# A change to a kernel

A Trainium2 kernel in raw Bass. Each change is traced through the code before it is run; then its result is given, and at the end why.

## The inputs

From the reference program:

~~~python
D_MODEL = 1024
BATCH = 1
SEQ = 256
DEPTH = 1
N_HEADS = 8
HEAD_DIM = 64
ATTN_WIDTH = N_HEADS * HEAD_DIM
KV_RANK = 128
IDX_HEADS = 8
IDX_DIM = 64
TOPK_MAX = 256
Q_BLOCK = 128
CHUNK = 128
GMLP_GROUPS = 4
GMLP_GROUP_DIM = 128
GMLP_WIDTH = GMLP_GROUPS * GMLP_GROUP_DIM
NUM_BUCKETS = 32
MAX_DISTANCE = 128
N_GROUPS = 4
EXPERTS_PER_GROUP = 8
N_EXPERTS = N_GROUPS * EXPERTS_PER_GROUP
TOP_K_INNER = 2
D_FF_EXPERT = 256
EPS = 1e-6
IN_SIZES = (ATTN_WIDTH, KV_RANK, IDX_HEADS * IDX_DIM, IDX_DIM, IDX_HEADS, GMLP_WIDTH, GMLP_WIDTH, D_MODEL, D_MODEL)
IN_COLS = ATTN_WIDTH + KV_RANK + IDX_HEADS * IDX_DIM + IDX_DIM + IDX_HEADS + 2 * GMLP_WIDTH + 2 * D_MODEL
DEPTH_2 = 2
D_RG = D_MODEL
RG_HEADS = 8
RG_HEAD_DIM = D_RG // RG_HEADS
D_ML = D_MODEL
ML_HEADS = 4
ML_HEAD_DIM = D_ML // ML_HEADS
D_MIX = D_RG + D_ML
D_IN = 2 * D_RG + 3 * D_ML
CONV_WIDTH = 4
RG_C = 8.0
ML_CHUNK = 128
_drawn_inputs = setup_inputs
def setup_inputs(seed=0):
    out = dict(first_inputs(seed))
    for name, value in second_inputs(seed + 1).items():
        if name != "x":
            out[name + "_2"] = value
    return out
def setup_inputs(seed=0):
    import zlib
    import numpy as np
    out = dict(_drawn_inputs(seed))
    spreads = {}
    factors = {'kv_norm_g': 4.859,
     'ln_v_g': 8.0,
     'ln_v_b': 8.0,
     'b_spatial': 8.0,
     'norm2_g': 3.461,
     'router_group_b': 3.947,
     'router_expert_b': 3.647,
     'final_norm_g': 5.505,
     'norm_g_2': 8.0,
     'rg_conv_b_2': 6.334,
     'rg_w_a_2': 3.06,
     'rg_b_a_2': 8.0,
     'rg_b_x_2': 8.0,
     'ml_conv_b_2': 8.0,
     'ml_w_if_2': 8.0,
     'ml_norm_g_2': 8.0,
     'final_g_2': 2.854}
    for name, (base, spread) in spreads.items():
        noise = np.random.default_rng([zlib.crc32(name.encode()), seed]).standard_normal(out[name].shape)
        drawn = base * np.exp(spread * noise) if base else spread * noise
        out[name] = __import__('jax').numpy.asarray(drawn.astype(out[name].dtype))
    for name, factor in factors.items():
        out[name] = (out[name] * factor).astype(out[name].dtype)
    return out
~~~

## The kernel

This version passes the check below. Parts that the changes do not touch are left out, as marked.

~~~python
from contextlib import ExitStack
import numpy as np
import concourse.bass as bass
from concourse import mybir
F32 = mybir.dt.float32
ALU = mybir.AluOpType
ACT = mybir.ActivationFunctionType
AX = mybir.AxisListType
P = 128
T = 256
TT = T // P
D = 1024
KB = D // P
# ... lines 14 to 18 left out
EG, EPG = 4, 8
EXPERTS = EG * EPG
FF = 256
EPS = 1e-6
LAYERS = 2
MLH, MLD = 4, 256
TAPS = 4
PAD = TAPS - 1
XW = T + 4
VW = MLD + 1
CW = 256
RING = 6
SLOTS = 64
# ... lines 32 to 37 left out
V_NORM, V_ADA, V_RCW, V_MCW, V_RCB, V_BA, V_BX, V_LAM = 0, 8, 32, 64, 96, 104, 112, 120
LOG1P = [1.0 / k for k in (17, 15, 13, 11, 9, 7, 5, 3)]
class Banks:
    def __init__(self, banks, done, free):
        self.banks, self.done, self.free = banks, done, free
        self.put, self.got, self.names = 0, 0, {}
    def acquire(self, pe, name=None):
        n = self.put
        self.put += 1
        self.names[name] = n + 1
        if n >= len(self.banks):
            pe.wait_ge(self.free, n + 1 - len(self.banks))
        return self.banks[n % len(self.banks)]
# ... lines 51 to 55 left out
    def upto(self, name):
        return self.names[name]
# ... lines 58 to 66 left out
def build(nc, a, out):
    with ExitStack() as ctx:
        def sb(name, shape):
            return ctx.enter_context(nc.sbuf_tensor(name, shape, F32))
# ... lines 71 to 77 left out
        rxp = sb("rxp", [P, KB * XW])
        mxp = sb("mxp", [P, KB * XW])
        s0, s1, s2, s3, s4 = (sb(f"s{i}", [P, MLH * 2 * VW]) for i in range(5))
        z0, z1, s5, s6, s7 = (sb(n, [P, 2048]) for n in ("z0", "z1", "s5", "s6", "s7"))
        vaug_t = sb("vaug", [P, TT * MLH * VW])
        w4 = sb("w4", [P, 1024])
        gateB = sb("gateB", [P, D])
        oth_t = sb("oth", [P, 2048])
        ident = sb("ident", [P, P])
        anti = sb("anti", [P, P])
        later = sb("later", [P, P])
        ones = sb("ones", [1, P])
# ... lines 90 to 93 left out
        rowsL = sb("rowsL", [P, LAYERS, P])
        rowsM = sb("rowsM", [16, LAYERS, P])
        colL = sb("colL", [P, LAYERS, P])
        colM = sb("colM", [P, LAYERS, 16])
        small = sb("small", [P, 64])
        rt_b = sb("rt_b", [1, EG + EXPERTS])
# ... lines 100 to 106 stand in the diff
        hb = sb("hb", [P, LAYERS, 2 * KB])
        gnat = sb("gnat", [P, TT, 8])
        rsc = sb("rsc", [MLH, 4])
        cols = sb("cols", [P, 4, MLH])
        logit = sb("logit", [P, TT, EG + EXPERTS])
        comb = sb("comb", [P, TT, EXPERTS])
# ... lines 113 to 116 left out
        lneg, labs, lsp, ly, lt = (lam[:, i, :, :] for i in range(5))
        squares = s7[:, :].rearrange("p (t d) -> p t d", t=TT)
        xn = tmp[:, :].rearrange("p (t d) -> p t d", t=TT)
        qT = s0[:, 0:1024].rearrange("p (b t) -> p b t", b=4)
        qiT = s0[:, 1024:2048].rearrange("p (b t) -> p b t", b=4)
# ... lines 122 to 150 left out
        lnb = gateB[:, 512:1024]
        wsn = oth_t[:, 0:512].rearrange("p (g j) -> p g j", g=GROUPS)
        wsT = oth_t[:, 512:1024].rearrange("p (g j) -> p g j", g=GROUPS)
        bsp = rxp[0:1, 0:512]
        wi_w = mxp[:, 0:64].rearrange("p (k n) -> p k n", k=KB)
        rt_w = mxp[:, 64:64 + KB * (EG + EXPERTS)].rearrange("p (k n) -> p k n", k=KB)
# ... lines 157 to 160 left out
        hgT = z0[:, 0:KB * P].rearrange("p (b s) -> p b s", b=KB)
# ... lines 162 to 164 left out
        ye = z1[:, 0:D]
        combT = s7[:, 0:512].rearrange("p (q t) -> p q t", q=2)
        pick = mxp[:, 512:1024].rearrange("p (q t s) -> p q t s", q=2, t=TT)
# ... lines 168 to 174 stand in the diff
        gfin = gateB
        rxv = rxp[:, :].rearrange("p (b t) -> p b t", b=KB)
        mxv = mxp[:, :].rearrange("p (b t) -> p b t", b=KB)
        def v8(s):
            return s[:, 0:2048].rearrange("p (b t) -> p b t", b=KB)
        rxc, thr, thi, aa, tl = v8(s0), v8(s1), v8(s2), v8(s3), v8(s4)
        zr, zm = v8(z0), v8(z1)
        mc, mqT, mkT = v8(s5), v8(s6), v8(s7)
# ... lines 183 to 190 stand in the diff
        inter = tmp[:, 1032:1032 + 2 * VW].rearrange("p (b c) -> p b c", b=2)
        vaug = vaug_t[:, :].rearrange("p (t h c) -> p t h c", t=TT, h=MLH)
# ... lines 193 to 196 left out
        ymT = v8(s4)
# ... lines 198 to 202 left out
        A = Banks(psum[0:4], sem("a_done"), sem("a_free"))
# ... lines 204 to 207 left out
        S = {n: sem(n) for n in (
            "x_loaded", "rows_loaded", "small_loaded", "attn_loaded", "rel_loaded", "const_ready", "rowsL_loaded",
            "ssq_ready", "root_wanted", "root_ready", "xn_ready", "relrow_ready", "relrow_stored", "bias_loaded",
            "relu_used", "idx_ready", "idx_masked", "sel_ready", "mask_ready", "sc_ready", "p_ready",
            "prob_ready", "cT_wanted", "ws_masked", "vln_ready", "mg_ready", "cbc_ready", "csil_ready", "gate_b_loaded",
# ... lines 213 to 220 stand in the diff
        def cols_of(w, c, n=CW):
            return w[:, c:c + n].rearrange("(k p) c -> p k c", p=P)
        w_in = a["w_in"][0]
        chunks = []
        def add(*parts):
            chunks.append(parts)
        full = lambda t: t[:, :].rearrange("p (k c) -> p k c", k=KB)
        def colpart(lo, n):
# ... lines 229 to 254 stand in the diff
            addt((colpart(0, 128), a["rg_w_a_2"][l].rearrange("h d e -> d h e")),
                 (colpart(128, 128), a["rg_w_x_2"][l].rearrange("h d e -> d h e")))
            for c in (D, 2 * D):
                for j in range(4):
                    addt((full, cols_of(wi2, c + j * CW)))
            for n in ("ml_w_q_2", "ml_w_k_2", "ml_w_v_2"):
                addt((full, a[n][l].rearrange("h (k p) e -> p (h k) e", p=P)))
            for c in (3 * D, 4 * D):
                for j in range(4):
                    addt((full, cols_of(wi2, c + j * CW)))
            for j in range(4):
                for kh in range(2):
                    addt((full, cols_of(a["w_out_2"][l][kh * D:(kh + 1) * D, :], j * CW)))
        E0 = NB1
        L0 = NB1 + 3 * EXPERTS
        block = ctx.enter_context(nc.Block())
        nparts = [len(c) for c in chunks] + [1] * (3 * EXPERTS) + [len(c) for c in tail]
# ... lines 272 to 274 left out
            fill_value.append(filled[n % RING])
# ... lines 276 to 282 stand in the diff
                pe.wait_ge(slot_full[n % RING], fill_value[n])
                return ring[n % RING]
            def tr(dst, src, k=P):
                return pe.transpose(dst, src, ident[0:k, 0:k])
            def transpose_x(ready, tag):
                pe.wait_ge(S["xn_ready"], ready)
                for kb in range(KB):
                    b = B.acquire(pe, f"hT{tag}{kb}")
# ... lines 291 to 293 left out
            def projT(w, m, rhs, pool, name=None, nk=KB, k0=0):
                b = pool.acquire(pe, name)
                for kb in range(nk):
                    mm = pe.matmul(b[:, 0:T], w[:, (k0 + kb) * CW + m * P:(k0 + kb) * CW + (m + 1) * P], rhs[:, kb, :],
# ... lines 298 to 300 left out
            def used(pool=A, mm=None):
                if mm is None:
                    chunk_free.append((pool.done, pool.put))
                else:
# ... lines 305 to 310 stand in the diff
            tr(b[:, 0:25], rowsA[0:25, :], 25).then_inc(B.done, 1)
            pe.wait_ge(S["rel_loaded"], 32)
            b = B.acquire(pe, "relrow")
            pe.matmul(b[0:HEADS, :], relw, reltab, start=True, stop=True).then_inc(B.done, 1)
            pe.wait_ge(S["rowsL_loaded"], 16 * 20)
            for l in range(LAYERS):
                b = B.acquire(pe, f"colL{l}")
# ... lines 318 to 321 left out
            w = chunk()
            wv = full(w)
            for tt in range(TT):
                b = A.acquire(pe, f"ckv{tt}")
# ... lines 326 to 330 left out
            used()
            pe.wait_ge(S["small_loaded"], 16 * 5)
            b = A.acquire(pe, "wi")
# ... lines 334 to 338 left out
            for name in ("q", "qi"):
                for j in range(2):
                    w = chunk()
# ... lines 342 to 347 stand in the diff
                for h in range(HEADS):
                    o = (h % 2) * 64
                    b = A.acquire(pe, f"idx{tt}{h}")
                    pe.matmul(b[:, 0:ns], qiT[o:o + 64, h // 2, tt * P:(tt + 1) * P], kiT[o:o + 64, 0:ns],
                              start=True, stop=True).then_inc(A.done, 1)
            pe.wait_ge(S["ckv_ready"], 1)
            b = B.acquire(pe, "cT")
# ... lines 355 to 359 left out
            for m in range(4):
                b = A.acquire(pe, f"K{m}")
                pe.matmul(b[:, 0:T], wuk[:, m * P:(m + 1) * P], cT, start=True, stop=True).then_inc(A.done, 1)
            for tt in range(TT):
                b = A.acquire(pe, f"V{tt}")
                pe.matmul(b[:, :], cT[:, tt * P:(tt + 1) * P], wuv, start=True, stop=True).then_inc(A.done, 1)
            for j in range(2):
                w = chunk()
# ... lines 368 to 373 stand in the diff
                    b = A.acquire(pe, f"v{j}{tt}")
                    for kb in range(KB):
                        mm = pe.matmul(b[:, 0:CW], hT[:, kb, tt * P:(tt + 1) * P], w[:, kb, :],
# ... lines 377 to 382 stand in the diff
                mm = tr(b[:, g * P:(g + 1) * P], wsn[:, g, :])
# ... lines 384 to 386 left out
            def gate_job():
                if not gate_jobs:
                    return
                j, m = gate_jobs.pop(0)
                if m == 0:
                    gst["w"] = chunk()
# ... lines 393 to 398 stand in the diff
                    o = (h % 2) * 64
                    for tt in range(TT):
                        ns = (tt + 1) * P
                        b = B.acquire(pe, f"S{h}{tt}")
# ... lines 403 to 405 left out
                        pe.matmul(b[:, 0:ns], qT[o:o + 64, h // 2, tt * P:(tt + 1) * P], kvT[o:o + 64, h // 2, 0:ns],
                                  start=False, stop=True).then_inc(B.done, 1)
                gate_job()
                if h >= 1:
# ... lines 410 to 412 left out
                    b = A.acquire(pe, f"pT{g}")
# ... lines 414 to 427 left out
            pe.wait_ge(S["ln_loaded"], 48)
# ... lines 429 to 445 left out
            for j in range(4):
                w = full(chunk())
                for tt in range(TT):
                    b = B.acquire(pe, f"xo{j}{tt}")
                    for kb in range(KB):
                        mm = pe.matmul(b[:, 0:CW], mgT[:, kb, tt * P:(tt + 1) * P], w[:, kb, :],
                                       start=(kb == 0), stop=(kb == KB - 1))
                    mm.then_inc(B.done, 1)
                used(B)
            transpose_x(2, "B")
            pe.wait_ge(B.free, B.upto("hTB7"))
            b = B.acquire(pe, "router")
            NR = EG + EXPERTS
            for tt in range(TT):
                for kb in range(KB):
                    pe.matmul(b[:, tt * NR:(tt + 1) * NR], hT[:, kb, tt * P:(tt + 1) * P], rt_w[:, kb, :],
# ... lines 462 to 475 stand in the diff
            fullest = pe.value_load(most[0:1, 0:1], min_val=0, max_val=T)
            assert RING == 6
# ... lines 478 to 483 left out
            def gather(p, q, first=False):
                pe.wait_ge(S["slots_ready"], p * 8 + 8)
                for hf in range(2):
                    for kb in range(4):
                        for tt in range(TT):
                            c = (4 * hf + kb) * P
                            mm = pe.matmul(psum[hf][:, kb * P:(kb + 1) * P], xg[:, tt, c:c + P], pick[:, q, tt, :],
# ... lines 491 to 580 left out
            state["n"] = L0
            for p in range(PAIRS):
                for done, n in ((S["gate_done"], 1), (S["gu_done"], 1), (S["down_done"], 4)):
                    chunk_free.extend([(done, n * (2 * p + 1)), (done, n * (2 * p + 2))])
# ... lines 585 to 613 stand in the diff
                    w = chunk()
                    for m in range(2):
                        projT(w, m, hT, A, f"rx{l}{2 * j + m}")
                    used()
                w = full(chunk())
                for h in range(KB):
                    pe.wait_ge(S["conv_ready"], l * KB + h + 1)
                    b = A.acquire(pe, f"ri{l}{h}")
                    pe.matmul(b[:, 0:T], w[:, h, 0:P], rxc[:, h, :], start=True, stop=True)
                    pe.matmul(b[:, T:2 * T], w[:, h, P:2 * P], rxc[:, h, :], start=True, stop=True).then_inc(A.done, 1)
                used()
                for name in ("rz", "mx"):
                    for j in range(4):
                        w = chunk()
                        for m in range(2):
                            projT(w, m, hT, A, f"{name}{l}{2 * j + m}")
                        used()
# ... lines 631 to 666 left out
                pe.wait_ge(S["gate_b_loaded"], 16 * 3 * LAYERS)
# ... lines 668 to 694 left out
                pe.wait_ge(S["row_ready"], 3 * (l + 1))
# ... lines 696 to 699 left out
                for c in range(TT):
                    for h in range(MLH):
# ... lines 702 to 704 left out
                        pe.matmul(b[:, 0:P], ident[:, :], later[:, :], start=False, stop=True).then_inc(A.done, 1)
# ... lines 706 to 720 left out
                    if c == 0:
                        pe.wait_ge(S["kw_ready"], MLH * (l + 1))
# ... lines 723 to 729 left out
                pe.wait_ge(S["hq_ready"], l + 1)
# ... lines 731 to 752 left out
        def _(sp):
            sp.dma_start(x[:, 0, :], a["x"][0, 0:P, :]).then_inc(S["x_loaded"], 16)
            sp.dma_start(x[:, 1, :], a["x"][0, P:T, :]).then_inc(S["x_loaded"], 16)
            def load(n, parts):
                if n >= RING:
                    sp.wait_ge(*chunk_free[n - RING])
                for dst, src in parts:
                    sp.dma_start(dst(ring[n % RING]), src).then_inc(slot_full[n % RING], 16)
# ... lines 761 to 770 left out
            with sp.Fori(1, PAIRS) as i:
                for k, (kind, used_sem, per_expert) in enumerate(kinds):
                    for par in range(2):
                        n0 = E0 + 2 * k + par
                        sp.wait_ge(used_sem, i * (2 * per_expert) + (par - 1) * per_expert)
                        dst, src = expert_part(i * 2 + par, kind)
                        sp.dma_start(dst(ring[n0 % RING]), src).then_inc(slot_full[n0 % RING], 16)
            for n, parts in enumerate(tail):
                load(L0 + n, parts)
            for tt in range(TT):
                sp.wait_ge(S["layer_done"], LAYERS + tt + 1)
# ... lines 782 to 784 left out
        def _(act):
# ... lines 786 to 792 left out
                    step(f(squares[:, tt, :], x[:, tt, :], ACT.Square, accum_out=small[:, tt:tt + 1]), S["ssq_ready"])
# ... lines 794 to 799 stand in the diff
            act.wait_ge(B.free, B.upto("colA"))
            step(f(csil[:, :], colA[:, 17:25], ACT.Tanh, scale=0.5), S["csil_tanh"])
# ... lines 802 to 805 left out
            out_copy(kiT, T)
# ... lines 807 to 816 stand in the diff
                    k = tt * HEADS + h
# ... lines 818 to 821 left out
            for m in range(4):
                out_copy(kvT[:, m, :], T)
            for tt in range(TT):
# ... lines 825 to 833 stand in the diff
            def gate_job():
# ... lines 835 to 840 stand in the diff
                    for tt in range(TT):
# ... lines 842 to 846 left out
                        step(f(prob[h % 2][tt][:, 0:ns], sc[:, tt, 0:ns], ACT.Exp, bias=rt[:, tt:tt + 1],
# ... lines 848 to 857 left out
            sumsq()
# ... lines 859 to 864 stand in the diff
                    if k == 0:
# ... lines 866 to 871 stand in the diff
                for hf in range(2):
                    act.wait_ge(S["gather_done"], p * 2 + (hf + 1))
                    f(hgT[:, 4 * hf:4 * hf + 4, :], psum[hf][:, :].rearrange("p (b s) -> p b s", b=4), ACT.Copy) \
# ... lines 875 to 877 left out
            def pair(p, q):
                act.wait_ge(S["gu_done"], p * 2 + 2)
                f(thgs, psum[3][:, 0:FF], ACT.Tanh, scale=0.5).then_inc(S["tanh_gate"], 1)
# ... lines 881 to 884 left out
                for hf in range(2):
                    if hf == 0:
# ... lines 887 to 889 left out
                    f(ye[:, hf * 512:(hf + 1) * 512], psum[5 + hf][:, :], ACT.Copy).then_inc(S["ye_ready"], 1)
            def gate_tanh(e, par):
# ... lines 892 to 896 left out
                f(thg[:, par, :], psum[par][:, :], ACT.Tanh, scale=0.5).then_inc(S["tanh_gate"], 1)
            with act.If(fullest < SLOTS + 1):
# ... lines 899 to 906 left out
            with act.Else():
                gate_tanh(0, 0)
                gate_tanh(1, 1)
                with act.Fori(1, EXPERTS // 2) as i:
                    for j in range(2):
                        gate_tanh(i * 2 + j, j)
# ... lines 913 to 930 stand in the diff
                    b = A.take(act)
                    if h == 0:
                        act.wait_ge(S["mod_ready"], l + 1)
                    step(f(thr[:, h, :], b[:, 0:T], ACT.Tanh, scale=0.5, bias=hb[:, l, h:h + 1]))
                    step(f(thi[:, h, :], b[:, T:2 * T], ACT.Tanh, scale=0.5, bias=hb[:, l, KB + h:KB + h + 1]), A.free)
                for h in range(KB):
                    step(f(aa[:, h, :], thr[:, h, :], ACT.Exp, scale=n4[:, 1, h:h + 1], bias=n4[:, 1, h:h + 1]))
                    step(f(tl[:, h, :], thr[:, h, :], ACT.Tanh, scale=n4[:, 0, h:h + 1], bias=n4[:, 0, h:h + 1]),
                         S["rg_gate"])
                def silu_part(dst, th_dst, name):
                    for m in range(KB):
                        b = A.take(act)
                        step(f(dst[:, m, :], b[:, 0:T], ACT.Copy))
                        step(f(th_dst[:, m, :], b[:, 0:T], ACT.Tanh, scale=0.5), A.free)
# ... lines 945 to 954 left out
                for h in range(MLH):
                    b = A.take(act)
                    step(f(mqT[:, 2 * h:2 * h + 2, :], b[:, :].rearrange("p (m t) -> p m t", m=2), ACT.Copy,
                           scale=0.5), A.free)
                for h in range(MLH):
                    b = A.take(act)
                    step(f(mkT[:, 2 * h:2 * h + 2, :], b[:, :].rearrange("p (m t) -> p m t", m=2), ACT.Copy,
                           scale=0.5), A.free)
                for hp in range(2):
                    b = A.take(act)
                    step(f(knat[:, 2 * hp:2 * hp + 2, :], b[:, :].rearrange("p (h c) -> p h c", h=2), ACT.Copy,
                           scale=0.5 * MLD ** -0.5), A.free)
# ... lines 967 to 984 left out
                act.wait_ge(S["row_wanted"], l + 1)
# ... lines 986 to 989 left out
                for c in range(TT):
                    for h in range(MLH):
# ... lines 992 to 998 left out
                        if c == 1:
                            b = A.take(act)
                            act.wait_ge(B.free, B.upto(f"cols{l}"))
                            if h >= 2:
                                act.wait_ge(S["hh_ready"], k8 - 1)
# ... lines 1004 to 1008 left out
                for c in range(TT):
                    for h in range(MLH):
                        act.wait_ge(S["hh_ready"], l * 8 + c * MLH + h + 1)
# ... lines 1012 to 1014 left out
            act.wait_ge(S["layer_done"], LAYERS)
# ... lines 1016 to 1018 left out
        def _(v):
            step = Chain(v, s_dve)
            tsc, stt, tten = v.tensor_scalar, v.scalar_tensor_tensor, v.tensor_tensor
# ... lines 1022 to 1031 left out
            def take_hT(scale, shift=None):
                for kb in range(KB):
                    b = B.take(v)
                    if shift is None:
                        step(tsc(hT[:, kb, :], b[:, 0:T], scale[:, kb:kb + 1], None, ALU.mult), B.free)
                    else:
                        step(tsc(hT[:, kb, :], b[:, 0:T], scale[:, kb:kb + 1], shift[:, kb:kb + 1], ALU.mult, ALU.add),
                             B.free)
            def log1p(dst, e, y, t):
                step(tsc(t, e, 2.0, None, ALU.add))
                step(v.reciprocal(t, t))
                step(tten(y, e, t, ALU.mult))
                step(tten(t, y, y, ALU.mult))
                step(tsc(dst, t, LOG1P[0], None, ALU.mult))
                for c in LOG1P[1:]:
                    step(stt(dst, dst, c, t, ALU.add, ALU.mult))
                step(stt(dst, dst, 1.0, y, ALU.add, ALU.mult))
                step(tsc(dst, dst, 2.0, None, ALU.mult))
# ... lines 1050 to 1057 left out
            for l in range(LAYERS):
                b = B.take(v)
                step(v.tensor_copy(colL[:, l, :], b[:, 0:P]))
                step(v.tensor_copy(colM[:, l, :], b[:, P:P + 16]), B.free)
# ... lines 1062 to 1068 stand in the diff
                ins = tsc(ckv[:, tt, :], ckv[:, tt, :], small[:, 6 + tt:7 + tt], None, ALU.mult)
                step(ins, S["ckv_ready"]) if tt == 1 else step(ins)
            v.wait_ge(A.free, A.upto("wi"))
            for tt in range(TT):
                ns = (tt + 1) * P
                for h in range(HEADS):
# ... lines 1075 to 1079 left out
                    else:
                        step(stt(idx[:, tt, 0:ns], r, wi[:, tt, h:h + 1], idx[:, tt, 0:ns], ALU.mult, ALU.add),
# ... lines 1082 to 1084 left out
            for tt in range(TT):
                ns = (tt + 1) * P
                v.wait_ge(S["idx_masked"], tt + 1)
                for r in range(TOPK // 8):
                    step(v.max(m8[:, :], idx[:, tt, 0:ns]))
# ... lines 1090 to 1095 stand in the diff
                step(v.bn_aggr(vst[:, 8 + 2 * tt:10 + 2 * tt], vst[:, 0:6]))
                step(v.tensor_copy(small[:, 12 + tt:13 + tt], vst[:, 9 + 2 * tt:10 + 2 * tt]))
            rstd(small[:, 12:14], small[:, 12:14], 1.0)
            v.wait_ge(S["ln_loaded"], 48)
            for tt in range(TT):
                step(tsc(gv[:, tt, :], gv[:, tt, :], vst[:, 8 + 2 * tt:9 + 2 * tt], small[:, 12 + tt:13 + tt],
                         ALU.subtract, ALU.mult))
                step(tten(gv[:, tt, :], gv[:, tt, :], lng, ALU.mult))
                ins = tten(gv[:, tt, :], gv[:, tt, :], lnb, ALU.add)
# ... lines 1105 to 1200 left out
            def act_own(p):
                v.wait_ge(S["tanh_gate"], p + 1)
                stt(sg[:, 0:FF], thgs, 1.0, psum[3][:, 0:FF], ALU.add, ALU.mult).then_inc(S["silu_ready"], 1)
                v.wait_ge(S["silu_ready"], p + 1)
                tten(he, psum[3][:, FF:2 * FF], sg[:, 0:FF], ALU.mult).then_inc(S["he_ready"], 1)
                v.wait_ge(S["he_ready"], p + 1)
            def mix_add(p):
                for r in range(4):
# ... lines 1209 to 1212 left out
                    tten(xs, psum[(7, 4)[r % 2]][:, :], xs, ALU.add).then_inc(S["down_out"], 2)
# ... lines 1214 to 1258 left out
            v.wait_ge(S["down_out"], 4 * EXPERTS)
            norm_x()
            v.wait_ge(S["gfin_loaded"], 16)
            for tt in range(TT):
                ins = stt(x[:, tt, :], x[:, tt, :], small[:, 2 + tt:3 + tt], gfin[:, :], ALU.mult, ALU.mult)
                if tt == 1:
# ... lines 1265 to 1288 stand in the diff
                        ins = stt(dst[:, m, :], src[:, m, j:j + T], wcol(j, m), dst[:, m, :], ALU.mult, ALU.add)
                        step(ins, signal) if j == TAPS - 1 else step(ins)
                if l == 0:
                    v.wait_ge(S["pads_ready"], 1)
                for m in range(KB):
                    v.wait_ge(A.free, A.upto(f"rx{l}{m}"))
                    conv(rxc, rxv, lambda j, m: colL[:, l, V_RCW + j * KB + m:V_RCW + j * KB + m + 1],
                         lambda m: colL[:, l, V_RCB + m:V_RCB + m + 1], m, S["conv_ready"])
                v.wait_ge(S["rg_gate"], KB * (l + 1))
                step(tten(thr[:, :, :], aa[:, :, :], aa[:, :, :], ALU.mult))
                step(stt(tl[:, :, :], thr[:, :, :], 1.0, tl[:, :, :], ALU.add, ALU.mult), S["rg_root_wanted"])
                step(stt(thi[:, :, :], thi[:, :, :], 1.0, rxc[:, :, :], ALU.add, ALU.mult))
                v.wait_ge(A.free, A.upto(f"rz{l}7"))
                step(stt(zr[:, :, :], mth[:, :, :], 1.0, zr[:, :, :], ALU.add, ALU.mult), S["z_used"])
                for m in range(KB):
                    v.wait_ge(A.free, A.upto(f"mx{l}{m}"))
                    conv(mc, mxv, lambda j, m: colL[:, l, V_MCW + j * KB + m:V_MCW + j * KB + m + 1],
# ... lines 1306 to 1314 left out
                v.wait_ge(S["gate_b_loaded"], 16 * 3 * LAYERS)
# ... lines 1316 to 1375 left out
                for j in range(4):
                    for tt in range(TT):
# ... lines 1378 to 1380 left out
                        ins = tten(xs, xs, hn[:, 0:CW], ALU.add)
                        step(ins, S["layer_done"]) if (j, tt) == (3, 1) else step(ins)
            norm_x()
            v.wait_ge(S["gfin_loaded"], 32)
            for tt in range(TT):
                step(stt(xn[:, tt, :], x[:, tt, :], small[:, 2 + tt:3 + tt], gfin[:, :], ALU.mult, ALU.mult),
                     S["layer_done"])
        @block.gpsimd
        def _(g):
            step = Chain(g, s_pool)
            step(g.memset(ident[:, :], 0.0))
            step(g.affine_select(out=ident[:, :], in_=ident[:, :], compare_op=ALU.not_equal, fill=1.0, base=0,
# ... lines 1393 to 1396 left out
            step(g.memset(later[:, :], 0.0))
# ... lines 1398 to 1404 stand in the diff
            step(g.memset(onesr[:, :], 1.0))
# ... lines 1406 to 1410 left out
            def vec(dst, name, src, s):
                g.dma_start(dst, src).then_inc(s, 16)
# ... lines 1413 to 1431 left out
            g.dma_start(norm2, bcast(a["norm2_g"][0], D)).then_inc(S["norm2_loaded"], 16)
            s = S["small_loaded"]
            NR = EG + EXPERTS
            g.dma_start(wi_w[:, :, :], cols_of(w_in, C_WI, 8)).then_inc(s, 16)
            g.dma_start(rt_w[:, :, 0:EG], cols_of(a["router_group_w"][0], 0, EG)).then_inc(s, 16)
            g.dma_start(rt_w[:, :, EG:NR], cols_of(a["router_expert_w"][0], 0, EXPERTS)).then_inc(s, 16)
# ... lines 1438 to 1442 left out
            g.dma_start(lng, bcast(a["ln_v_g"][0], 512)) \
                .then_inc(S["ln_loaded"], 16)
            g.dma_start(lnb, bcast(a["ln_v_b"][0], 512)).then_inc(S["ln_loaded"], 16)
            g.dma_start(bsp[0:1, :], a["b_spatial"].rearrange("a g i -> a (g i)")).then_inc(S["ln_loaded"], 16)
# ... lines 1447 to 1463 left out
            for l in range(LAYERS):
# ... lines 1465 to 1468 left out
                        .then_inc(S["gate_b_loaded"], 16)
# ... lines 1470 to 1482 stand in the diff
    n = np.maximum(T - 1 - np.arange(512), 0)
# ... lines 1484 to 1489 left out
def kernel(**inputs):
# ... lines 1491 to 1498 left out
    out = nc.dram_tensor("out", (1, T, D), F32, kind="ExternalOutput").ap()
# ... lines 1500 to 1502 left out
~~~

## The check

Each version is built for the chip and then run in the instruction-level simulator with its race detector on. The run must end, and the outputs must be finite and agree with the reference within bounds. A version can fail by a data race, a semaphore race, a deadlock, NaN or inf, wrong values, a read of memory that it has not written, or a refusal by the build. The simulator fills memory that was never written with NaN and refuses most reads of bytes that still belong to an earlier tile. The race detector takes semaphore waits and drains, with what follows from them, as order. Queue order serves between TensorE's matmuls and transposes, except in the row-tile case below; on another engine it does not order a compute instruction's write after an earlier compute instruction's read, whatever the distance. It also counts as data races, when nothing orders them, two engines on one PSUM bank and 32-partition quadrant, reads included; two matmuls from different row tiles of one tiling mode into one bank and quadrant; and two Pool instructions in which different Q7 cores both read or both write the same 16 partitions, the cores being counted from each operand's start partition. A wait on an engine's compute instruction covers its earlier compute instructions. Most reads of SBUF or PSUM bytes last written under another tensor's name are refused, padding included.

## Change 1, to the kernel above

~~~diff
--- before.py
+++ after.py
@@ -100,7 +100,8 @@
         wif = sb("wif", [P, LAYERS, 24, 8])
         bif = sb("bif", [MLH, LAYERS, 2])
         csil = sb("csil", [P, KB])
-        modc = sb("modc", [P, 16])
+        adac = sb("adac", [P, LAYERS, 3 * KB])
+        allone = sb("allone", [P, P])
         gs = sb("gs", [P, KB])
         n4 = sb("n4", [P, 2, KB])
         lam = sb("lam", [P, 5, LAYERS, KB])
@@ -168,7 +169,9 @@
         pickw = mxp[:, 1024:1536].rearrange("p (q t s) -> p q t s", q=2, t=TT)
         slotno = mxp[:, 1536:1536 + SLOTS]
         upto = rxp[:, 512:512 + P]
-        allone = rxp[:, 640:640 + P]
+        csil32 = rxp[:, 896:896 + KB * 32].rearrange("p (k n) -> p k n", k=KB)
+        quarters = rxp[:, 1152:1152 + CW]
+        every32 = rxp[:, 1408:1409]
         key = rxp[:, 768:768 + TT * EXPERTS].rearrange("p (t e) -> p t e", t=TT)
         member = rxp[:, 832:832 + TT * EXPERTS].rearrange("p (t e) -> p t e", t=TT)
         norm2 = oth_t[:, 1024:2048]
@@ -183,8 +186,7 @@
         mth = v8(tmp)
         mvT = v8(s3)
         rows = s2[0:MLH, 0:8 * T].rearrange("p (r t) -> p r t", r=8)
-        adab = z1[0:1, 0:D]
-        cBC = v8(z0)[:, :, 0:P]
+        gdiag = z0[:, 0:KB * P].rearrange("p (k n) -> p k n", k=KB)
         ebuf = tmp[:, 256:512].rearrange("p (b t) -> p b t", b=2)
         stb = tmp[:, 512:768].rearrange("p (b t) -> p b t", b=2)
         hn = tmp[:, 768:768 + VW]
@@ -213,8 +215,8 @@
             "exp_wanted", "exp_ready", "comb_ready", "tanh_gate", "silu_ready", "he_ready", "gu_done",
             "gate_done", "down_done", "down_out", "gfin_loaded", "x_stored", "mod_ready", "conv_ready", "rg_gate", "rg_root_wanted",
             "rg_root", "mconv_ready", "mtanh_ready", "mc_ready", "pads_ready", "lf_wanted", "lf_ready",
-            "row_wanted", "row_ready", "kw_ready", "hh_ready", "hq_ready", "y_ready",
-            "adab_loaded", "layer_done", "sp_wanted", "sp_ready", "csil_wanted", "csil_tanh", "hT_ready", "ln_loaded",
+            "row_wanted", "row_ready", "kw_ready", "hh_ready", "hq_ready",
+            "layer_done", "sp_wanted", "sp_ready", "csil_wanted", "csil_tanh", "hT_ready", "ln_loaded",
             "norm2_loaded", "routed", "most_ready", "slots_ready", "gather_done", "gather_ready", "combT_done",
             "combT_ready", "ye_ready", "mixed", "heT_done", "heT_ready", "down_half",
             "z_used", "rg_done", "oth_ready", "ckv_ready", "rstd_used", "hb_ready")}
@@ -229,26 +231,32 @@
             return lambda t: full(t)[:, :, lo:lo + n]
         add((colpart(0, 128), cols_of(w_in, C_CKV, 128)), (colpart(128, 64), cols_of(w_in, C_KI, 64)),
             (colpart(192, 64), cols_of(w_in, C_KI, 64)))
+        ada_left = [(l, j) for l in range(LAYERS) for j in range(3 * D // CW)]
+        def add_ada(n=1):
+            for _ in range(n):
+                l, j = ada_left.pop(0)
+                add((full, cols_of(a["w_ada_2"][l], j * CW)))
         for c in (C_Q, C_QI, C_U, C_V):
             for j in range(2):
                 add((full, cols_of(w_in, c + j * CW)))
+                add_ada()
         for c in (C_GA, C_GB):
             for j in range(4):
                 add((full, cols_of(w_in, c + j * CW)))
+                add_ada()
         for j in range(4):
             add((lambda t: full(t)[:, 0:4, :], cols_of(a["w_proj_a"][0], j * CW)),
                 (lambda t: full(t)[:, 4:8, :], cols_of(a["w_proj_b"][0], j * CW)))
         for j in range(4):
             add((full, cols_of(a["w_out"][0], j * CW)))
+        add_ada(8)
+        assert not ada_left
         first_expert_chunk = len(chunks)
-        assert first_expert_chunk == 25
         NB1 = first_expert_chunk
         tail = []
         def addt(*parts):
             tail.append(parts)
         for l in range(LAYERS):
-            for j in range(12):
-                addt((full, cols_of(a["w_ada_2"][l], j * CW)))
             wi2 = a["w_in_2"][l]
             for j in range(4):
                 addt((full, cols_of(wi2, j * CW)))
@@ -276,7 +284,7 @@
         chunk_free = []
         @block.tensor
         def _(pe):
-            state = {"n": 0, "free": 0}
+            state = {"n": 0, "free": 0, "ada": 0}
             def chunk(k=None):
                 n = state["n"]
                 state["n"] += 1
@@ -305,6 +313,31 @@
                     state["free"] += 1
                     mm.then_inc(chunk_used, 1)
                     chunk_free.append((chunk_used, state["free"]))
+            def ada_columns():
+                n = state["ada"] - 1
+                pe.wait_ge(A.free, A.upto(f"ada{n}"))
+                b = A.acquire(pe, f"adac{n}")
+                for m in range(2):
+                    mm = pe.matmul(b[:, m:m + 1], quarters[:, m * P:(m + 1) * P], every32, start=True, stop=True)
+                mm.then_inc(A.done, 1)
+            def ada_job():
+                n = state["ada"]
+                state["ada"] += 1
+                if n:
+                    state["ada"] = n
+                    ada_columns()
+                    state["ada"] = n + 1
+                else:
+                    pe.wait_ge(S["csil_ready"], 1)
+                w = full(chunk())
+                b = A.acquire(pe, f"ada{n}")
+                for k in range(2):
+                    for quarter in range(4):
+                        kb = 2 * quarter + k
+                        mm = pe.matmul(b[32 * quarter:32 * (quarter + 1), 0:CW], csil32[:, kb, :], w[:, kb, :],
+                                       start=(k == 0), stop=(k == 1))
+                mm.then_inc(A.done, 1)
+                used()
             pe.wait_ge(S["const_ready"], 1)
             pe.wait_ge(S["rows_loaded"], 16 * 5)
             b = B.acquire(pe, "colA")
@@ -342,6 +375,7 @@
                     for m in range(2):
                         projT(w, m, hT, A, f"{name}{2 * j + m}")
                     used()
+                    ada_job()
             pe.wait_ge(A.free, A.upto("qi3"))
             for tt in range(TT):
                 ns = (tt + 1) * P
@@ -368,6 +402,7 @@
                 for m in range(2):
                     projT(w, m, hT, A, f"u{2 * j + m}")
                 used()
+                ada_job()
             for j in range(2):
                 w = full(chunk())
                 for tt in range(TT):
@@ -377,6 +412,7 @@
                                        start=(kb == 0), stop=(kb == KB - 1))
                     mm.then_inc(A.done, 1)
                 used()
+                ada_job()
             pe.wait_ge(S["ws_masked"], 1)
             b = A.acquire(pe, "wsT")
             for g in range(GROUPS):
@@ -393,6 +429,7 @@
                 projT(gst["w"], m, hT, A, f"g{2 * j + m}")
                 if m == 1:
                     used()
+                    ada_job()
             for h in range(HEADS + 1):
                 gate_job()
                 if h < HEADS:
@@ -462,14 +499,17 @@
                               start=(kb == 0), stop=False)
                 mm = pe.matmul(b[:, tt * NR:(tt + 1) * NR], ones[0:1, :], rt_b[0:1, :], start=False, stop=True)
             mm.then_inc(B.done, 1)
+            for _ in range(8):
+                ada_job()
+            ada_columns()
             pe.wait_ge(S["routed"], TT)
             b = B.acquire(pe, "rank")
             pe.matmul(b[:, 0:EXPERTS], upto, member[:, 0, :], start=True, stop=True)
             pe.matmul(b[:, EXPERTS:2 * EXPERTS], upto, member[:, 1, :], start=True, stop=False)
-            pe.matmul(b[:, EXPERTS:2 * EXPERTS], allone, member[:, 0, :], start=False, stop=True)
-            for tt in range(TT):
-                pe.matmul(b[:, 2 * EXPERTS:3 * EXPERTS], allone, member[:, tt, :], start=(tt == 0), stop=(tt == 1))
-            pe.matmul(b[:, 3 * EXPERTS:3 * EXPERTS + SLOTS], allone, upto[:, 0:SLOTS], start=True, stop=True) \
+            pe.matmul(b[:, EXPERTS:2 * EXPERTS], allone[:, :], member[:, 0, :], start=False, stop=True)
+            for tt in range(TT):
+                pe.matmul(b[:, 2 * EXPERTS:3 * EXPERTS], allone[:, :], member[:, tt, :], start=(tt == 0), stop=(tt == 1))
+            pe.matmul(b[:, 3 * EXPERTS:3 * EXPERTS + SLOTS], allone[:, :], upto[:, 0:SLOTS], start=True, stop=True) \
                 .then_inc(B.done, 1)
             pe.wait_ge(A.free, A.put)
             pe.wait_ge(S["most_ready"], 1)
@@ -585,29 +625,11 @@
             assert len(chunk_free) == L0
             pe.wait_ge(S["down_out"], 4 * EXPERTS)
             for l in range(LAYERS):
-                pe.wait_ge(S["csil_ready"], 1)
-                b = A.acquire(pe, f"mod{l}")
-                for j in range(8):
-                    w = chunk()
-                    for m in range(2):
-                        c = 2 * j + m
-                        for kb in range(KB):
-                            mm = pe.matmul(b[:, c:c + 1], w[:, kb * CW + m * P:kb * CW + (m + 1) * P],
-                                           csil[:, kb:kb + 1], start=(kb == 0), stop=(kb == KB - 1))
-                    if j < 7:
-                        used(mm=mm)
-                mm.then_inc(A.done, 1)
-                used()
                 pe.wait_ge(S["cbc_ready"], l + 1)
-                pe.wait_ge(S["adab_loaded"], 16 * (l + 1))
-                for j in range(4):
-                    w = full(chunk())
-                    b = A.acquire(pe, f"gate{l}{j}")
-                    for kb in range(KB):
-                        pe.matmul(b[:, 0:CW], cBC[:, kb, :], w[:, kb, :], start=(kb == 0), stop=False)
-                    pe.matmul(b[:, 0:CW], ones[0:1, :], adab[0:1, j * CW:(j + 1) * CW], start=False,
-                              stop=True).then_inc(A.done, 1)
-                    used()
+                for hf in range(2):
+                    b = A.acquire(pe, f"gate{l}{hf}")
+                    pe.matmul(b[:, :], allone[:, :], gdiag[:, 4 * hf:4 * hf + 4, :], start=True, stop=True) \
+                        .then_inc(A.done, 1)
                 transpose_x(3 + l, f"L{l}")
                 pe.wait_ge(B.free, B.upto(f"hTL{l}7"))
                 for j in range(4):
@@ -794,6 +816,15 @@
             def out_copy(dst, n, func=ACT.Copy, **k):
                 b = A.take(act)
                 step(f(dst, b[:, 0:n], func, **k), A.free)
+            ada = {"n": 0}
+            def ada_columns():
+                l, j = divmod(ada["n"] - 1, 3 * D // CW)
+                out_copy(adac[:, l, 2 * j:2 * j + 2], 2)
+            def ada_job():
+                if ada["n"]:
+                    ada_columns()
+                ada["n"] += 1
+                out_copy(quarters, CW)
             act.wait_ge(S["x_loaded"], 32)
             sumsq()
             roots(1, small[:, 2:4])
@@ -807,10 +838,13 @@
             b = A.take(act)
             step(f(wi, b[:, 0:16].rearrange("p (t h) -> p t h", t=TT), ACT.Copy, scale=IDX_SCALE), A.free)
             roots(2, small[:, 6:8])
-            for m in range(4):
-                out_copy(qT[:, m, :], T)
-            for m in range(4):
-                out_copy(qiT[:, m, :], T)
+            act.wait_ge(S["sp_wanted"], 1)
+            step(f(labs, labs, ACT.Exp, scale=-1.0), S["sp_ready"])
+            for dst in (qT, qiT):
+                for m in range(4):
+                    out_copy(dst[:, m, :], T)
+                    if m % 2:
+                        ada_job()
             for tt in range(TT):
                 ns = (tt + 1) * P
                 for h in range(HEADS):
@@ -825,9 +859,12 @@
                 out_copy(vnat[:, tt, :], 512)
             for m in range(4):
                 out_copy(guT[:, m, :], T, ACT.Gelu_apprx_tanh)
+                if m % 2:
+                    ada_job()
             for j in range(2):
                 for tt in range(TT):
                     out_copy(gv[:, tt, j * CW:(j + 1) * CW], CW, ACT.Gelu_apprx_tanh)
+                ada_job()
             out_copy(wsT, 512)
             roots(3, small[:, 12:14])
             gates = [(tga, m) for m in range(KB)] + [(tgb, m) for m in range(KB)]
@@ -835,6 +872,8 @@
                 if gates:
                     t, m = gates.pop(0)
                     out_copy(t[:, m, :], T, ACT.Tanh, scale=0.5)
+                    if m % 2:
+                        ada_job()
             for h in range(HEADS + 1):
                 gate_job()
                 if h < HEADS:
@@ -859,6 +898,8 @@
             roots(4, small[:, 2:4])
             for tt in range(TT):
                 for k in range(2):
+                    ada_job()
+                    ada_job()
                     act.wait_ge(S["exp_wanted"], 2 * tt + k + 1)
                     n = (EG, EPG)[k]
                     src = rt[:, 8:12] if k == 0 else rt[:, 16:24]
@@ -866,6 +907,7 @@
                         step(f(rt[:, 12:16], src, ACT.Exp, accum_out=rt[:, 7:8]), S["exp_ready"])
                     else:
                         step(f(rt[:, 24:32], src, ACT.Exp), S["exp_ready"])
+            ada_columns()
             act.wait_ge(S["most_ready"], 1)
             fullest = act.value_load(most[0:1, 0:1], min_val=0, max_val=T)
             def gathered(p, q):
@@ -913,18 +955,15 @@
             act.wait_ge(S["down_out"], 4 * EXPERTS)
             sumsq()
             roots(5, small[:, 2:4])
-            act.wait_ge(S["sp_wanted"], 1)
-            step(f(labs, labs, ACT.Exp, scale=-1.0), S["sp_ready"])
             for l in range(LAYERS):
                 if l == 0:
                     act.wait_ge(S["rstd_used"], 1)
                 else:
                     act.wait_ge(S["layer_done"], l)
-                out_copy(modc[:, :], 16)
-                for j in range(4):
-                    out_copy(gateB[:, j * CW:(j + 1) * CW], CW)
                 sumsq()
                 roots(6 + 2 * l, small[:, 2:4])
+                for hf in range(2):
+                    out_copy(gateB[:, hf * 512:(hf + 1) * 512], 512)
                 for m in range(KB):
                     out_copy(rxv[:, m, PAD:PAD + T], T)
                 for h in range(KB):
@@ -1062,7 +1101,11 @@
             take_hT(colA[:, 0:8])
             v.wait_ge(S["csil_tanh"], 1)
             step(stt(csil[:, :], csil[:, :], 1.0, colA[:, 17:25], ALU.add, ALU.mult))
-            step(tsc(csil[:, :], csil[:, :], 0.5, None, ALU.mult), S["csil_ready"])
+            step(tsc(csil[:, :], csil[:, :], 0.5, None, ALU.mult))
+            step(v.tensor_copy(csil32, csil[:, :].unsqueeze(2).broadcast_to([P, KB, 32])), S["csil_ready"])
+            step(tsc(lneg, colL[:, :, V_LAM:V_LAM + KB], -1.0, None, ALU.mult))
+            step(tten(labs, lneg, colL[:, :, V_LAM:V_LAM + KB], ALU.max))
+            step(tsc(hb[:, :, :], colL[:, :, V_BA:V_BA + 2 * KB], 0.5, None, ALU.mult), S["sp_wanted"])
             v.wait_ge(A.free, A.upto("ckv1"))
             rstd(small[:, 6:8], small[:, 4:6], 1.0 / RANK)
             for tt in range(TT):
@@ -1090,6 +1133,9 @@
                     step(v.match_replace(idx[:, tt, 0:ns], m8[:, :], idx[:, tt, 0:ns], TAKEN))
                 step(tsc(maskb[:, tt, 0:ns], idx[:, tt, 0:ns], TAKEN, None, ALU.is_equal))
                 step(tsc(maskb[:, tt, 0:ns], maskb[:, tt, 0:ns], -1.0, BIG, ALU.add, ALU.mult), S["sel_ready"])
+            v.wait_ge(S["sp_ready"], 1)
+            log1p(lsp, labs, ly, lt)
+            step(stt(lsp, lneg, 0.0, lsp, ALU.max, ALU.add))
             v.wait_ge(A.free, A.upto("v11"))
             for tt in range(TT):
                 step(v.bn_stats(vst[:, 0:6], gv[:, tt, :]))
@@ -1265,24 +1311,21 @@
                     step(ins, S["rstd_used"])
                 else:
                     step(ins)
-            step(tsc(lneg, colL[:, :, V_LAM:V_LAM + KB], -1.0, None, ALU.mult))
-            step(tten(labs, lneg, colL[:, :, V_LAM:V_LAM + KB], ALU.max), S["sp_wanted"])
-            v.wait_ge(S["sp_ready"], 1)
-            log1p(lsp, labs, ly, lt)
-            step(stt(lsp, lneg, 0.0, lsp, ALU.max, ALU.add))
-            step(tsc(hb[:, :, :], colL[:, :, V_BA:V_BA + 2 * KB], 0.5, None, ALU.mult), S["hb_ready"])
             for l in range(LAYERS):
-                step(v.tensor_copy(cBC[:, :, :], csil[:, :].unsqueeze(2).broadcast_to([P, KB, P])), S["cbc_ready"])
+                mod = adac[:, l, :]
+                if l == 0:
+                    v.wait_ge(A.free, A.upto("adac23"))
+                step(tten(mod, mod, colL[:, l, V_ADA:V_ADA + 3 * KB], ALU.add))
+                step(tten(gdiag, ident[:, :].unsqueeze(1).broadcast_to([P, KB, P]),
+                          mod[:, 2 * KB:3 * KB].unsqueeze(2).broadcast_to([P, KB, P]), ALU.mult), S["cbc_ready"])
+                step(stt(gs[:, :], mod[:, KB:2 * KB], 1.0, colL[:, l, V_NORM:V_NORM + KB], ALU.add, ALU.mult))
+                step(tsc(n4[:, 0, :], lsp[:, l, :], 4.0, None, ALU.mult))
+                step(tsc(n4[:, 1, :], lsp[:, l, :], -4.0, None, ALU.mult), S["mod_ready"])
                 norm_x()
                 for tt in range(TT):
                     ins = tsc(xn[:, tt, :], x[:, tt, :], small[:, 2 + tt:3 + tt], None, ALU.mult)
                     step(ins, S["xn_ready"]) if tt == 1 else step(ins)
-                v.wait_ge(A.free, A.upto(f"mod{l}"))
-                step(tten(modc[:, :], modc[:, :], colL[:, l, V_ADA:V_ADA + 16], ALU.add))
-                step(stt(gs[:, :], modc[:, 8:16], 1.0, colL[:, l, V_NORM:V_NORM + KB], ALU.add, ALU.mult))
-                step(tsc(n4[:, 0, :], lsp[:, l, :], 4.0, None, ALU.mult))
-                step(tsc(n4[:, 1, :], lsp[:, l, :], -4.0, None, ALU.mult), S["mod_ready"])
-                take_hT(gs, modc)
+                take_hT(gs, mod)
                 def conv(dst, src, wcol, bcol, m, signal):
                     step(tsc(dst[:, m, :], src[:, m, 0:T], wcol(0, m), bcol(m), ALU.mult, ALU.add))
                     for j in range(1, TAPS):
@@ -1398,7 +1441,10 @@
             step(g.affine_select(out=later[:, :], in_=later[:, :], compare_op=ALU.is_ge, fill=-BIG, base=0,
                                  pattern=[[1, P]], channel_multiplier=-1))
             step(g.memset(ones[:, :], 1.0))
-            step(g.memset(allone, 1.0))
+            step(g.memset(allone[:, :], 1.0))
+            step(g.memset(every32, 0.0))
+            for quarter in range(4):
+                step(g.memset(rxp[32 * quarter:32 * quarter + 1, 1408:1409], 1.0))
             step(g.memset(upto, 1.0))
             step(g.affine_select(out=upto, in_=upto, compare_op=ALU.is_ge, fill=0.0, base=0, pattern=[[1, P]],
                                  channel_multiplier=-1))
@@ -1470,13 +1516,9 @@
             g.wait_ge(S["vln_ready"], 1)
             g.dma_start(gfin[:, :], bcast(a["final_norm_g"], D)).then_inc(S["gfin_loaded"], 16)
             g.wait_ge(S["rstd_used"], 1)
-            step(g.memset(rxp[:, :], 0.0))
-            step(g.memset(mxp[:, :], 0.0))
-            step(g.memset(vaug_t[:, :], 1.0), S["pads_ready"])
-            for l in range(LAYERS):
-                if l:
-                    g.wait_ge(S["layer_done"], l)
-                g.dma_start(adab[0:1, :], a["b_ada_2"][l:l + 1, 2 * D:3 * D]).then_inc(S["adab_loaded"], 16)
+            step(g.memset(rxv[:, :, 0:PAD], 0.0))
+            step(g.memset(mxv[:, :, 0:PAD], 0.0))
+            step(g.memset(vaug[:, :, :, MLD:VW], 1.0), S["pads_ready"])
             g.wait_ge(S["layer_done"], LAYERS)
             g.dma_start(gfin[:, :], bcast(a["final_g_2"], D)).then_inc(S["gfin_loaded"], 16)
 def bucket_of_distance():
~~~

### Trace

1. Hunks in order.
   - Buffers: `modc` goes; `adac` [P,2,24] and `allone` [P,P] come. `rxp` gets `csil32` 896:1152, `quarters` 1152:1408 and `every32` at 1408. `adab` and `cBC` become `gdiag` on `z0`.
   - Semaphores: `y_ready` and `adab_loaded` leave the list.
   - Chunks: 24 ada chunks move from `tail` into `chunks`.
   - PE: `ada_columns` and `ada_job`; jobs after the q, qi, u, v and gate chunks and after the router; the gate becomes ones times `gdiag`.
   - ACT: the mirrored jobs, softplus Exp moved up, gate copies after `roots`.
   - DVE: `csil32`, `lneg`/`labs`/`hb` early, `log1p` in the middle, `mod`/`gdiag`/`gs`/`n4` at layer start.
   - Pool: `allone` and `every32` memsets, pad-only memsets, no `adab` DMA.

2. Space and overlap. Growth is 192 + 512 - 64 = 640 bytes per partition; some `sb` lines are left out, so no total can be formed. `rxp` is 8*260 = 2080 wide. Printed views are `bsp` 0:512, `upto` 512:640, `key` 768:832, `member` 832:896, then 896:1152, 1152:1408 and 1408:1409. They are disjoint. Views in the left-out lines are not visible.

3. Chunk order. Before: 1+8+8+4+4 = 25. After: 49, with 8 ada chunks among Q/QI/U/V, 8 among GA/GB and 8 after `w_out`, which is 24 = 2*12. PE takes q0, ada0, q1, ada1, and so on; `gate_job` calls `ada_job` at m == 1, after its chunk's `used()`; the last eight follow the router. Does the moved base disturb the six-slot loops? 49 mod 6 = 1, as 25 mod 6 was. L0 = 49+96 = 145, and 145 mod 6 = 1 like 121. `fill_value` is built from the new lists. The ring arithmetic holds.

4. Bank order in A, PE against ACT. First trip: PE acquires q0, q1, ada0; ACT takes qT0, qT1, then `quarters`, with no columns at n = 0. Second: q2, q3, adac0, ada1 against qT2, qT3, `ada_columns`, `quarters`. For V, PE does two tt then a job, and ACT the same. Gates run a job on odd m on both sides. End: PE does 8 jobs and `ada_columns()` with n = 23; ACT does 4*2 jobs and one `ada_columns` with divmod(23,12) = (1,11), columns 22:24. Equal sequences.

5. Can `pe.wait_ge(A.free, A.upto(f"ada{n}"))` lock? It asks ACT to have copied the previous ada bank. In the head loop that bank was produced two gate jobs earlier; before reaching it ACT needs exponentials of a head whose S matmuls PE issued earlier. Some middle lines are left out, but the matching A order puts that gate copy before the later pT copies. At the router, ACT takes two jobs before each `exp_wanted`; PE runs all eight before waiting for `routed`, and they depend on no routing result. No cycle appears.

6. WAR on `quarters`: ACT rewrites it for ada n+1 only after taking adac n, whose A.done comes from the matmul that reads it. RAW: the A.free wait above. `chunk_free` gets A.done after the last ada matmul, and matmuls complete in program order.

7. The ada matmuls themselves. Output `b[32*quarter:32*(quarter+1), 0:CW]` has M = 32, K = 128, starts 0/32/64/96. The Trainium skill's TensorE page gives these starts as legal column tiles. All use the full row range, so no two row tiles meet. k is outer and quarter inner: is an accumulation cleared by another quarter's start? The PSUM page clears by bank and written quadrant, so each quadrant's start at k = 0 touches only itself. kb = 2*quarter+k covers 0..7 once. All 128 rows are written before ACT copies them.

8. `every32` is zero except at partitions 0, 32, 64, 96. The column matmul therefore sums one row per quarter and gives feature m*P+p on partition p. Its two start=True outputs do not accumulate afterwards, so the second clearing bits is harmless. Column 2j+m matches `V_ADA + c`.

9. `every32` and `allone` writers. Three of the four one-partition Pool memsets start at other quadrants, so different Q7 cores write the same partition groups as the full memset. Each goes through `step`; the Chain body is left out, but every dependent sequence of Pool compute in the kernel rests on it. PE's order: further chained Pool steps follow, then the DMAs issued by Pool that PE waits for (`rows_loaded`).

10. Softplus. DVE writes `labs` and `hb`, then `sp_wanted`; ACT waits for it after `roots(2)`. DVE reaches `sp_wanted` before the `ckv1` wait and needs nothing later from ACT. `log1p` waits for `sp_ready`. `hb_ready` is no longer raised: does a waiter remain? The printed `hb` reads follow `mod_ready`; no printed line waits for `hb_ready`. A left-out wait cannot be excluded.

11. Layer start. DVE waits `A.upto("adac23")`, adds 24 bias columns. V_ADA = 8 to V_RCW = 32 leaves exactly 24 rows, and the colL copy reads all 128 transposed columns. The rowsL DMA lines are left out. `gdiag[k,kb,n]` = ident[k,n]*mod[k,16+kb]; ones times it gives the gate at kb*128+n in every row, 512 columns, one bank. `z0` held `hgT`, finished by `down_out`; in layer 1, `zr` readers precede the final adds on DVE.

12. Progress. PE does two gate banks, then `transpose_x`; ACT does `sumsq`, `roots(6+2l)`, then two gate copies; DVE does `gdiag`, `norm_x`, `xn_ready`. No wait points backwards. ACT overwrites `small` and `gateB` only after `rstd_used` or `layer_done`. DVE's use of `gateB` follows waits for rx copies, which ACT issues later. `n4` for layer 1 is rewritten after DVE's `rg_gate` wait and layer 0's end.

13. Pads. The old memset covered all of `rxp`. Conv reads `src[:, m, j:j+T]`, columns 0..258: 0..2 from Pool, 3..258 from ACT; 259 is never read. ACT's writes are disjoint from Pool's, so losing the `adab_loaded` order costs nothing there. DVE waits `pads_ready`; PE inherits it by `conv_ready` before `vaug`. Column 256 of `vaug` is Pool's; the writer of 0:256 is left out.

14. Weighing. No fault follows from printed lines. The riskiest access is PE's read of `quarters` into adac, closed by the A.free wait on `ada{n}` and the matching take order. Residual doubt lies in the left-out `rxp` views, a hidden `hb_ready` wait and the rowsL loads. The forecast is a pass.

Verdict before the run: it passes the check (chance of passing: 82 in 100).

### Result

The version passed the check.

## Why change 1 passed

A near version failed with a data race:

~~~text
RaceCondition: Single-core race (core 0)
WRITE(rxp) without proper synchronization with prior op WRITE(rxp) which is Pool instruction #85, but this WRITE is only synchronized with Pool instructions through #77.
Prior Instruction I-7931 :  PL Memset wait:S[rstd_used]>=1 out=[dt.float32@rxp_set:[[2080, 128], [1, 2080]]] mode=Const constant=0  update:S[pool_step]++1
Current Instruction I-4696 : ACT Activation wait:S[a_done]>=126 out=[dt.float32@rxp_set+3:[[2080, 128], [1, 256]]] in=[dt.float32@bank1_set:[[512, 128], [1, 256]], 0, 1, 0] func=ActivationFunctionType.Copy  update:S[a_free]++1
~~~

From that version to this one:

~~~diff
--- before.py
+++ after.py
@@ -1517,7 +1517,7 @@
             g.dma_start(gfin[:, :], bcast(a["final_norm_g"], D)).then_inc(S["gfin_loaded"], 16)
             g.wait_ge(S["rstd_used"], 1)
-            step(g.memset(rxp[:, :], 0.0))
-            step(g.memset(mxp[:, :], 0.0))
-            step(g.memset(vaug_t[:, :], 1.0), S["pads_ready"])
+            step(g.memset(rxv[:, :, 0:PAD], 0.0))
+            step(g.memset(mxv[:, :, 0:PAD], 0.0))
+            step(g.memset(vaug[:, :, :, MLD:VW], 1.0), S["pads_ready"])
             g.wait_ge(S["layer_done"], LAYERS)
             g.dma_start(gfin[:, :], bcast(a["final_g_2"], D)).then_inc(S["gfin_loaded"], 16)
~~~

The easiest place to break was the order between Pool's clearing of `rxp` and ACT's copies into it. In the earlier kernel Pool issued the `adab` DMA after its chained memsets. PE waited on `adab_loaded` before the gate matmuls, so ACT, taking later A banks, likely inherited order after the memsets. The change removes that DMA and wait. ACT's layer-0 entry wait, which the change leaves as it was, is `act.wait_ge(S["rstd_used"], 1)`, the same event that releases Pool, so it orders neither after the other.

The near version kept `g.memset(rxp[:, :], 0.0)`. The message names that memset, Pool #85, against the ACT Copy to `rxp_set+3`, 256 columns, synchronised only through Pool #77. Its 2080 columns include ACT's.

This version writes `rxv[:, :, 0:PAD]`, columns 0 to 2 of each 260-wide block. ACT writes `rxv[:, m, PAD:PAD + T]`, columns 3 to 258. No byte is shared, so no order is needed. `conv` reads up to column 3 + 255 = 258 and never 259. DVE waits for `pads_ready` before reading the pads. The deciding rule, that two engines' writes to the same bytes need synchronisation, comes from the message and the stated check. The `mxp` and `vaug_t` memsets were narrowed likewise; no message shows a race there.

On a chip. No chip run of this version is shown, and a pass in the simulator leaves that open.

The trace in hindsight. The forecast was right. Step 13 decided it: it saw the lost `adab_loaded` order and set columns 0 to 2 against 3 to 258, though step 14 ranked the `quarters` read as riskier. Step 5 is false in "they depend on no routing result": PE's ada columns wait for ACT's copies, and ACT waits for `exp_wanted` after every two of the eight jobs. There is still no cycle, since the router bank is signalled before those jobs. Step 2 is false in its list of printed `rxp` views: it omits `rxv`, which spans all 2080 columns and overlaps every view listed, so those are kept apart from `rxv` by time and not by space. Steps 2, 9, 10, 11 and 13 leaned partly on left-out lines: other `rxp` views, the Chain body, a hidden `hb_ready` wait, the rowsL loads, layer-1 `zr` readers and the `vaug` writer. The pass settles these doubts for the simulated run only.

To carry over. When a change removes a DMA and its wait, find which earlier writes on the issuing engine other engines were ordered behind through it, and check that those writes now share no bytes (in PSUM, no bank and quadrant) with later reads or writes, or have another wait.
